# A change to a kernel

A Trainium2 kernel in Tile. Each change is traced through the code before it is run; then its result is given, and at the end why.

## The inputs

From the reference program:

~~~python
D_MODEL = 1024
BATCH = 1
SEQ = 1024
DEPTH = 1
CHUNK = 64
N_PAST_CHUNKS = 8
BAND = (N_PAST_CHUNKS + 1) * CHUNK
ATT_HEADS = 8
ATT_HEAD_DIM = 64
ATT_WIDTH = ATT_HEADS * ATT_HEAD_DIM
MAX_REL = 256
N_REL = 2 * MAX_REL + 1
DN_HEADS = 4
DN_HEAD_DIM = 128
DN_WIDTH = DN_HEADS * DN_HEAD_DIM
CONV_K = 4
D_FF = 4 * D_MODEL
EPS = 1e-6
SPLITS = [ATT_WIDTH, 2 * ATT_WIDTH, 3 * ATT_WIDTH,
          3 * ATT_WIDTH + 3 * DN_WIDTH,
          3 * ATT_WIDTH + 4 * DN_WIDTH,
          3 * ATT_WIDTH + 4 * DN_WIDTH + DN_HEADS]
IN_COLS = 3 * ATT_WIDTH + 4 * DN_WIDTH + 2 * DN_HEADS
kernel_name = "hymba_chunkattn_gdn_hybrid"
_drawn_inputs = setup_inputs
def setup_inputs(seed: int = 0) -> dict:
    key = jax.random.key(seed)
    ks = jax.random.split(key, 16)
    f32 = jnp.float32
    def nrm(k, shape, s):
        return jax.random.normal(k, shape, f32) * s
    x = nrm(ks[0], (BATCH, SEQ, D_MODEL), 1.0)
    mix_norm_gain = 1.0 + nrm(ks[1], (DEPTH, D_MODEL), 0.05)
    w_in = nrm(ks[2], (DEPTH, D_MODEL, IN_COLS), D_MODEL ** -0.5)
    att_q_gain = 1.0 + nrm(ks[3], (DEPTH, ATT_HEAD_DIM), 0.05)
    att_k_gain = 1.0 + nrm(ks[4], (DEPTH, ATT_HEAD_DIM), 0.05)
    rel_bias = nrm(ks[5], (DEPTH, ATT_HEADS, N_REL), 0.2)
    att_out_gain = 1.0 + nrm(ks[6], (DEPTH, ATT_WIDTH), 0.05)
    dn_conv_w = nrm(ks[7], (DEPTH, CONV_K, 3 * DN_WIDTH), CONV_K ** -0.5)
    dn_a_log = jnp.log(jax.random.uniform(ks[8], (DEPTH, DN_HEADS), f32, 1.0, 16.0))
    dt = jnp.exp(jax.random.uniform(ks[9], (DEPTH, DN_HEADS), f32,
                                    float(np.log(1e-3)), float(np.log(1e-1))))
    dn_dt_bias = dt + jnp.log(-jnp.expm1(-dt))
    dn_out_gain = 1.0 + nrm(ks[10], (DEPTH, DN_HEAD_DIM), 0.05)
    w_out = nrm(ks[11], (DEPTH, D_MODEL, D_MODEL), D_MODEL ** -0.5)
    ffn_norm_gain = 1.0 + nrm(ks[12], (DEPTH, D_MODEL), 0.05)
    w_ff1 = nrm(ks[13], (DEPTH, D_MODEL, D_FF), D_MODEL ** -0.5)
    w_ff2 = nrm(ks[14], (DEPTH, D_FF, D_MODEL), D_FF ** -0.5)
    return {"x": x, "mix_norm_gain": mix_norm_gain, "w_in": w_in,
            "att_q_gain": att_q_gain, "att_k_gain": att_k_gain, "rel_bias": rel_bias,
            "att_out_gain": att_out_gain, "dn_conv_w": dn_conv_w, "dn_a_log": dn_a_log,
            "dn_dt_bias": dn_dt_bias, "dn_out_gain": dn_out_gain, "w_out": w_out,
            "ffn_norm_gain": ffn_norm_gain, "w_ff1": w_ff1, "w_ff2": w_ff2}
def setup_inputs(seed=0):
    import zlib
    import numpy as np
    out = dict(_drawn_inputs(seed))
    spreads = {}
    factors = {'dn_out_gain': 2.783, 'att_k_gain': 2.688}
    for name, (base, spread) in spreads.items():
        noise = np.random.default_rng([zlib.crc32(name.encode()), seed]).standard_normal(out[name].shape)
        drawn = base * np.exp(spread * noise) if base else spread * noise
        out[name] = __import__('jax').numpy.asarray(drawn.astype(out[name].dtype))
    for name, factor in factors.items():
        out[name] = (out[name] * factor).astype(out[name].dtype)
    return out
~~~

## The kernel

This version passes the check below. Parts that the changes do not touch are left out, as marked.

~~~python
from contextlib import ExitStack
import concourse.bass as bass
import concourse.tile as tile
from concourse import bass_utils, mybir
from concourse.masks import make_identity
from concourse._compat import with_exitstack
F32 = mybir.dt.float32
F32R = mybir.dt.float32r
AF = mybir.ActivationFunctionType
ALU = mybir.AluOpType
AX = mybir.AxisListType
P = 128
SEQ = 1024
DM = 1024
NKT = DM // P
NT = SEQ // P
TH = 512
TPH = TH // P
ATT_H = 8
ATT_D = 64
MAX_REL = 256
DN_H = 4
CONV_K = 4
DFF = 4 * DM
FB = 512
EPS = 1e-6
NEG = -1.0e30
AQ, AK, AV = 0, 512, 1024
DQ, DK, DV = 1536, 2048, 2560
DG, DAB = 3072, 3584
WIN = 640
N_W = 10
@with_exitstack
def hymba_kernel(
    ctx: ExitStack,
    tc: tile.TileContext,
    x: bass.AP,
    mix_gain: bass.AP,
    w_in: bass.AP,
    q_gain: bass.AP,
    k_gain: bass.AP,
    bias_win: bass.AP,
# ... lines 43 to 46 left out
    dn_gain: bass.AP,
    w_out: bass.AP,
    ffn_gain: bass.AP,
    w_ff1: bass.AP,
    w_ff2: bass.AP,
    out: bass.AP,
):
    nc = tc.nc
    PS = bass.MemoryType.PSUM
    cpool = ctx.enter_context(tc.tile_pool(name="cpool", bufs=1))
    wpool = ctx.enter_context(tc.tile_pool(name="wpool", bufs=N_W))
    pages = ctx.enter_context(tc.tile_pool(name="pages", bufs=2))
    spool = ctx.enter_context(tc.tile_pool(name="spool", bufs=12))
    dram = ctx.enter_context(tc.tile_pool(name="dram", bufs=1, space=bass.MemoryType.DRAM))
    ps_a = ctx.enter_context(tc.tile_pool(name="ps_a", bufs=3, space=PS))
    ps_t = ctx.enter_context(tc.tile_pool(name="ps_t", bufs=2, space=PS))
    ps_o = ctx.enter_context(tc.tile_pool(name="ps_o", bufs=1, space=PS))
    ps_d = ctx.enter_context(tc.tile_pool(name="ps_d", bufs=2, space=PS))
    slots = {"u": 24, "at": 8, "on": 2, "cv": 5, "dk": 8, "kn": 8, "pp": 7, "x": 2, "raw": 2, "jq": 2, "jv": 2, "jg": 2}
    def page(tag, name, dt=F32, w=512):
        if tag in ("wh", "wl"):
            return wpool.tile([P, w], dt, tag=tag, name=name)
        return pages.tile([P, w], dt, tag=tag, name=name, bufs=slots[tag])
    def small(st, name, n):
        return spool.tile([P, 16 if st == "t" else 8], F32, tag="sm" + st, name=name)[:, 0:n]
    def bank(pool, name):
        return pool.tile([P, 512], F32, tag="bk", name=name)
    def b4(ap):
        return ap.rearrange("p (a b) -> p a b", a=4)
    ident = cpool.tile([P, P], F32, name="ident")
    make_identity(nc, ident)
    tri_u = cpool.tile([P, P], F32, name="tri_u")
    tri_s = cpool.tile([P, P], F32, name="tri_s")
    ones = cpool.tile([P, P], F32, name="ones")
# ... lines 81 to 86 left out
    tri_ur = cpool.tile([P, P], F32R, name="tri_ur")
    tri_sr = cpool.tile([P, P], F32R, name="tri_sr")
    nc.vector.tensor_copy(tri_ur, tri_u)
    nc.vector.tensor_copy(tri_sr, tri_s)
    mhalf = cpool.tile([P, 16], F32, name="mhalf")
    nc.gpsimd.memset(mhalf, -0.5)
    def rsqrt(st, ss, n, scale, eps, name):
        v = small(st, name + "_v", n)
        nc.gpsimd.tensor_scalar(v, ss, scale, eps, ALU.mult, ALU.add)
        y = small(st, name + "_y", n)
        nc.gpsimd.tensor_tensor(y, v, mhalf[:, 0:n], ALU.pow)
        t = small(st, name + "_t", n)
        nc.gpsimd.tensor_tensor(t, y, y, ALU.mult)
        nc.gpsimd.tensor_tensor(t, t, v, ALU.mult)
        nc.gpsimd.tensor_scalar(t, t, -0.5, 1.5, ALU.mult, ALU.add)
        r = small(st, name + "_r", n)
        nc.gpsimd.tensor_tensor(r, y, t, ALU.mult)
        return r
    def split(src, hi, lo, hi_eng, lo_eng):
        if hi_eng is nc.scalar:
            nc.scalar.copy(hi, src)
        else:
            hi_eng.tensor_copy(hi, src)
        lo_eng.tensor_tensor(lo, src, hi.bitcast(F32), ALU.subtract)
    lo_turn = [0]
    def load_w(src, name):
        raw = wpool.tile([P, 512], F32, tag="wr", name=name + "_r", bufs=3)
        nc.sync.dma_start(out=raw, in_=src)
        hi = page("wh", name + "_h", F32R)
        lo = page("wl", name + "_l", F32R)
        lo_turn[0] += 1
        split(raw, hi, lo, nc.scalar, nc.gpsimd if lo_turn[0] % 2 else nc.vector)
        return hi, lo
    def mm3(ps, terms):
        n = 3 * len(terms)
        i = 0
        for (ah, al), (bh, bl) in terms:
            for a, b in ((ah, bh), (ah, bl), (al, bh)):
                nc.tensor.matmul(ps, a, b, start=(i == 0), stop=(i == n - 1))
                i += 1
    def norm_group(ts, load, gain, u, name, tag):
        G = len(ts)
        W = G * P
        col = (ts[0] % TPH) * P
        xs = []
        for i in range(0, G, 2):
            n = min(2, G - i)
            nm = f"{name}{ts[i]}"
            ss = small("u", nm + "_ss", 2 * n)
            xp = []
            for q in range(n):
                xp.append(load(ts[i + q]))
                x2 = [page(tag, f"{nm}_{q}{j}") for j in range(2)]
                xs.append(x2)
                nc.scalar.activation(x2[0], xp[q][0], AF.Square, accum_out=ss[:, q:q + 1])
                nc.vector.tensor_tensor_reduce(x2[1], xp[q][1], xp[q][1], 1.0, 0.0, ALU.mult, ALU.add,
                                               ss[:, n + q:n + q + 1])
            st = small("u", nm + "_st", n)
            nc.gpsimd.tensor_tensor(st, ss[:, 0:n], ss[:, n:2 * n], ALU.add)
            r = rsqrt("u", st, n, 1.0 / DM, EPS, nm)
            for q in range(n):
                nc.scalar.mul(xs[i + q][0], xp[q][0], r[:, q:q + 1])
                nc.vector.tensor_scalar(xs[i + q][1], xp[q][1], r[:, q:q + 1], None, ALU.mult)
        per = 4 // G
        for b in range(NKT // per):
            tp = bank(ps_t, f"{name}{ts[0]}_tp{b}")
            for i in range(per):
                k = b * per + i
                for q in range(G):
                    nc.tensor.transpose(tp[:, i * W + q * P:i * W + (q + 1) * P],
                                        xs[q][k // 4][:, (k % 4) * P:(k % 4 + 1) * P], ident)
            for i in range(per):
                k = b * per + i
                src = tp[:, i * W:(i + 1) * W]
                if not isinstance(u[k], tuple):
                    if k % 2:
                        nc.scalar.mul(u[k][:, col:col + W], src, gain[:, k:k + 1])
                    else:
                        nc.vector.tensor_scalar(u[k][:, col:col + W], src, gain[:, k:k + 1], None, ALU.mult)
                    continue
                hi, lo = (h[:, col:col + W] for h in u[k])
                nc.scalar.mul(hi, src, gain[:, k:k + 1])
                nc.vector.scalar_tensor_tensor(lo, src, gain[:, k:k + 1], hi.bitcast(F32),
                                               ALU.mult, ALU.subtract)
    def load_x(t, name):
        xt = [page("kn", f"{name}{j}") for j in range(2)]
        with tc.high_priority():
            for j in range(2):
                nc.sync.dma_start(out=xt[j], in_=x[0, t * P:(t + 1) * P, j * 512:(j + 1) * 512])
        return xt
    def row_load(src, w, name):
        t = cpool.tile([P, w], F32, name=name)
        nc.sync.dma_start(out=t, in_=src.partition_broadcast(P))
        return t
    mgain = cpool.tile([P, NKT], F32, name="mgain")
    nc.sync.dma_start(out=mgain, in_=mix_gain)
    fgain = cpool.tile([P, NKT], F32, name="fgain")
    nc.sync.dma_start(out=fgain, in_=ffn_gain)
    gq = row_load(q_gain, ATT_D, "gq")
    gk = row_load(k_gain, ATT_D, "gk")
    gqk = cpool.tile([P, ATT_D], F32, name="gqk")
    nc.vector.scalar_tensor_tensor(gqk, gq, ATT_D ** -0.5, gk, ALU.mult, ALU.mult)
    again = cpool.tile([P, 4], F32, name="again")
# ... lines 190 to 192 left out
    nc.scalar.activation(nea, nea, AF.Exp)
    nc.vector.tensor_scalar(nea, nea, -1.0, None, ALU.mult)
    cw = cpool.tile([P, 12, CONV_K], F32, name="cw")
    nc.sync.dma_start(out=cw, in_=conv_w)
    nc.vector.tensor_scalar(cw, cw, 0.5, None, ALU.mult)
    dng = cpool.tile([P, 1], F32, name="dng")
    nc.sync.dma_start(out=dng, in_=dn_gain)
    tails = cpool.tile([P, 12, 3], F32, name="tails")
    nc.gpsimd.memset(tails, 0.0)
    wab = cpool.tile([P, NKT, 8], F32, name="wab")
    nc.sync.dma_start(out=wab, in_=w_in[:, DAB:DAB + 8].rearrange("(k p) c -> p k c", p=P))
    wab2 = cpool.tile([P, NKT, 16], F32R, name="wab2")
    split(wab, wab2[:, :, 0:8], wab2[:, :, 8:16], nc.scalar, nc.vector)
    state = [cpool.tile([P, 4, P], F32, name=f"state{i}") for i in range(2)]
    nc.gpsimd.memset(state[0], 0.0)
    qk_dr = {k: dram.tile([NT, P, 512], F32, name=f"{k}_dr") for k in ("qh", "ql", "kh", "kl")}
    v_dr = dram.tile([NT, P, 512], F32, name="v_dr")
    dq_dr = dram.tile([NT, P, 4, P], F32, name="dq_dr")
    dv_dr = dram.tile([NT, P, 4, P], F32, name="dv_dr")
    dg_dr = dram.tile([NT, P, 4, P], F32, name="dg_dr")
    a_dr = dram.tile([NT, P, 512], F32, name="a_dr")
    x_dr = dram.tile([P, 1024], F32, name="x_dr")
    y_dr = dram.tile([P, 1024], F32, name="y_dr")
    kt_dr = dram.tile([NT, P, 512], F32, name="kt_dr")
    h_dr = dram.tile([NT, 2, P, 512], F32, name="h_dr")
    f_dr = dram.tile([DFF // P, P, SEQ], F32, name="f_dr")
    mix = [[None, None] for _ in range(NT)]
    def make_u():
        u = [[(page("u", f"uh{hf}_{k}", F32R), page(("u", "at")[hf], f"ul{hf}_{k}", F32R))
              for k in range(NKT)] for hf in range(2)]
        for hf in range(2):
            norm_group(range(TPH * hf, TPH * hf + TPH), lambda t: load_x(t, f"x{t}"), mgain, u[hf], "u", "dk")
            yield u
    def interleave(*gens):
        done = [0.0] * len(gens)
        live = set(range(len(gens)))
        while live:
            i = min(live, key=lambda k: done[k])
            g, w = gens[i]
            try:
                done[i] += next(g) / w
            except StopIteration:
                live.discard(i)
    def load_block(col, name):
        return [load_w(w_in[k * P:(k + 1) * P, col:col + 512], f"{name}_{k}") for k in range(NKT)]
    def proj_T(u, w, ct, name):
        ps = bank(ps_a, name)
        s = slice(ct * P, (ct + 1) * P)
        mm3(ps, [((w[k][0][:, s], w[k][1][:, s]), u[k]) for k in range(NKT)])
        return ps
    def proj_N(u, w, t, name):
        ps = bank(ps_a, name)
        s = slice(t * P, (t + 1) * P)
        mm3(ps, [((u[k][0][:, s], u[k][1][:, s]), w[k]) for k in range(NKT)])
        return ps
    def silu2(y, dst, name):
        th = page("cv", name + "_th")
        nc.scalar.activation(th, y, AF.Tanh)
        nc.vector.scalar_tensor_tensor(dst, th, 1.0, y, ALU.add, ALU.mult)
    def spill(dst, hf, ct, src):
        nc.sync.dma_start(out=dst[4 * hf:4 * hf + 4, :, ct, :].rearrange("c p t -> p c t"), in_=b4(src))
    def delta_proj(u, col, base, name, dst, res=None):
        w = load_block(col, f"w{name}")
        tl = cpool.tile([P, 4, 3], F32, name=f"tl{name}")
# ... lines 257 to 281 left out
    def gate_proj(u):
        w = load_block(DG, "wg")
        for hf in range(2):
            for ct in range(4):
                n = f"g{hf}{ct}"
                ps = proj_T(u[hf], w, ct, n + "_ps")
                y = page("cv", n + "_y")
                nc.scalar.mul(y, ps, 0.5)
                silu2(y, y, n)
                spill(dg_dr, hf, ct, y)
                yield 5200
    def ab_proj(u):
# ... lines 294 to 301 left out
        ps = bank(ps_o, "abt")
# ... lines 303 to 305 left out
        def s3(ap):
            return ap.rearrange("p (t c) -> p t c", c=4)
        lo, hi, a, b, m, g, e = (cpool.tile([P, 32], F32, name=f"ab_{k}") for k in ("lo", "hi", "a", "b", "m", "g", "e"))
# ... lines 309 to 318 left out
        beta = cpool.tile([P, 32], F32, name="beta")
# ... lines 320 to 325 left out
        edec = cpool.tile([P, 3, 32], F32, name="edec")
        nc.scalar.activation(edec.rearrange("p a b -> p (a b)"), dps[:, 0:96], AF.Exp)
        nbe = cpool.tile([P, 32], F32, name="nbe")
        nc.vector.scalar_tensor_tensor(nbe, beta, -1.0, edec[:, 0, :], ALU.mult, ALU.mult)
        gh = cpool.tile([P, 32], F32R, name="gh")
        gl = cpool.tile([P, 32], F32, name="gl")
        nc.vector.tensor_copy(gh, g)
        nc.vector.tensor_tensor(gl, g, gh.bitcast(F32), ALU.subtract)
        return dict(beta=beta, edec=edec, nbe=nbe, gh=gh.bitcast(F32), gl=gl)
    def att_proj(u, col, kind, res=None):
        w = load_block(col, f"wa{kind}")
        for t in range(NT):
# ... lines 338 to 368 left out
    def bc_mask(m):
        return m.unsqueeze(1).broadcast_to([P, 4, P])
    def bc_row(s):
        return s.unsqueeze(2).broadcast_to([P, 4, P])
    def four(ps, lhs, rhs):
        for h in range(4):
            hs = slice(h * P, (h + 1) * P)
            nc.tensor.matmul(ps[:, hs], lhs(h, hs), rhs(h, hs), start=True, stop=True)
    def four_t(ps, src):
        for h in range(4):
            nc.tensor.transpose(ps[:, h * P:(h + 1) * P], src(h), ident)
    def head(t):
        return lambda h: t[:, h * P:(h + 1) * P]
    def decay(tag, n, ab, h4, msk, lhs, eng):
        g1 = page(tag, n + "g1", F32R)
        g2 = page(tag, n + "g2", F32R)
        eng.tensor_tensor(b4(g1), bc_mask(msk), bc_row(ab["gh"][:, h4]), ALU.mult)
        nc.gpsimd.tensor_tensor(b4(g2), bc_mask(msk), bc_row(ab["gl"][:, h4]), ALU.mult)
        dp = bank(ps_d, n + "d")
        nc.tensor.matmul(dp, lhs, g1, start=True, stop=False)
        nc.tensor.matmul(dp, lhs, g2, start=False, stop=True)
        L = page(tag, n)
        nc.scalar.activation(L, dp, AF.Exp)
        return L
    def sumsq(sq, st, tp, n):
        nc.scalar.activation(sq, tp, AF.Square)
        ss = small(st, n + "_ss", 4)
        nc.vector.tensor_reduce(ss, b4(sq), AX.X, ALU.add)
        return ss
    def delta_prep(dk, ab, res):
        for c in range(NT):
# ... lines 400 to 406 left out
            L = decay("pp", n + "_L", ab, h4, tri_s, tri_ur, nc.vector)
# ... lines 408 to 423 left out
            A = page("pp", n + "_A")
# ... lines 425 to 456 left out
    def delta_merge(c, res):
        n = f"m{c}"
        Xp, Yp, Cp, Ap = (page("pp", n + k) for k in ("_xb", "_yb", "_cb", "_ab"))
        X, Y, C = b4(Xp), b4(Yp), b4(Cp)
        A64 = Ap[64:128, 0:256].rearrange("p (h e) -> p h e", h=4)
        for t in (Xp, Yp, Cp):
            nc.gpsimd.memset(t, 0.0)
        for dst, src in ((X, x_dr), (Y, y_dr)):
            for b in range(4):
                bs = slice(32 * b, 32 * b + 32)
                nc.sync.dma_start(
                    out=dst[bs, :, bs],
                    in_=src[16 * c + 4 * b:16 * c + 4 * b + 4, :].rearrange(
                        "h (r e) -> r h e", e=32))
        asrc = a_dr[c].rearrange("r (h e) -> r h e", h=4)
        for r0, c0 in ((32, 0), (96, 64)):
            nc.sync.dma_start(out=C[r0:r0 + 32, :, c0:c0 + 32], in_=asrc[r0:r0 + 32, :, c0:c0 + 32])
        nc.sync.dma_start(out=A64, in_=asrc[64:128, :, 0:64])
        yield 0
        p1 = bank(ps_d, n + "_p1")
        s1 = page("pp", n + "_s1")
        for c0 in (0, 64):
            for h in range(4):
                nc.tensor.matmul(p1[c0:c0 + 32, 32 * h:32 * h + 32], C[c0:c0 + 64, h, c0:c0 + 32],
                                 Y[c0:c0 + 64, h, c0 + 32:c0 + 64], start=True, stop=True)
            nc.scalar.copy(s1[c0:c0 + 32, 0:128], p1[c0:c0 + 32, 0:128])
        yield 500
        p2 = bank(ps_d, n + "_p2")
        for c0 in (0, 64):
            cs = slice(c0, c0 + 32)
            for h in range(4):
                hs = slice(32 * h, 32 * h + 32)
                nc.tensor.matmul(p2[cs, hs], X[cs, h, cs], s1[cs, hs], start=True, stop=True)
            nc.scalar.mul(Y[cs, :, c0 + 32:c0 + 64], p2[cs, 0:128].rearrange("p (h e) -> p h e", h=4), -1.0)
        yield 500
        tp = bank(ps_d, n + "_tp")
        for h in range(4):
            nc.tensor.transpose(tp[0:64, h * 64:h * 64 + 64], Y[0:64, h, 0:64], ident[0:64, 0:64])
            nc.tensor.matmul(tp[0:64, 256 + h * 64:320 + h * 64], A64[:, h, :], Y[64:128, h, 64:128],
                             start=True, stop=True)
        x1 = s1
        nc.scalar.copy(x1[0:64, :], tp[0:64, :])
        yield 700
        p4 = bank(ps_d, n + "_p4")
        for h in range(4):
            hs = slice(h * 64, h * 64 + 64)
            nc.tensor.matmul(p4[0:64, hs], x1[0:64, hs], x1[0:64, 256 + h * 64:320 + h * 64],
                             start=True, stop=True)
        nc.scalar.mul(Y[0:64, :, 64:128], p4[0:64, 0:256].rearrange("p (h e) -> p h e", h=4), -1.0)
        res[c] = Yp
        yield 400
    def delta_state(c, ab, knTs, Ys, D):
        n = f"c{c}"
        T = "wh" if c + 1 < NT else "jv"
        h4 = slice(4 * c, 4 * c + 4)
        knT = knTs[c]
        S, S2 = state[c % 2], state[(c + 1) % 2]
        dq, dv, dg = (page(k, f"{n}_{k}") for k in ("jq", "jv", "jg"))
        for t, src in ((dq, dq_dr), (dv, dv_dr), (dg, dg_dr)):
            nc.sync.dma_start(out=b4(t), in_=src[c])
        ktail = page("cv", n + "_kt")
        nc.sync.dma_start(out=ktail, in_=kt_dr[c])
        tp = bank(ps_d, n + "_tpv")
        four_t(tp, head(dv))
        vb = page("cv", n + "_vb")
        nc.vector.tensor_tensor(b4(vb), b4(tp), bc_row(ab["beta"][:, h4]), ALU.mult)
        yield 500
        pk = bank(ps_d, n + "_pk")
        four(pk, lambda h, hs: knT[:, hs], lambda h, hs: S[:, h, :])
        rr = page(T, n + "_r")
        for h in range(4):
            hs = slice(h * P, (h + 1) * P)
            nc.vector.scalar_tensor_tensor(
                rr[:, hs], pk[:, hs], ab["nbe"][:, 4 * c + h:4 * c + h + 1], vb[:, hs],
                ALU.mult, ALU.add)
        yield 900
        pvn = bank(ps_d, n + "_pv")
        Y = Ys.pop(c)
        four(pvn, lambda h, hs: Y[:, hs], lambda h, hs: rr[:, hs])
        vn = page(T, n + "_vn")
        nc.scalar.copy(vn, pvn)
        yield 900
        pq = bank(ps_d, n + "_pq")
        four(pq, lambda h, hs: dq[:, hs], lambda h, hs: S[:, h, :])
        o = page("cv", n + "_o")
        nc.vector.tensor_tensor(b4(o), b4(pq), bc_row(ab["edec"][:, 0, h4]), ALU.mult)
        yield 900
        pS = bank(ps_d, n + "_pS")
        four(pS, lambda h, hs: ktail[:, hs], lambda h, hs: vn[:, hs])
        for h in range(4):
            nc.vector.scalar_tensor_tensor(
                S2[:, h, :], S[:, h, :], ab["edec"][:, 2, 4 * c + h:4 * c + h + 1],
                pS[:, h * P:(h + 1) * P], ALU.mult, ALU.add)
        D[c] = dq, dg, vn, o
        yield 900
    def delta_out(c, ab, knTs, D):
        n = f"c{c}"
        T = "wh" if c + 1 < NT else "cv"
        h4 = slice(4 * c, 4 * c + 4)
        knT = knTs[c]
        dq, dg, vn, o = D.pop(c)
        Lt = decay(T, n + "_Lt", ab, h4, tri_u, tri_sr, nc.gpsimd)
        yield 450
        tp = bank(ps_d, n + "_tpq")
        four_t(tp, head(dq))
        nq = rsqrt("c", sumsq(tp, "c", tp, n + "q"), 4, 1.0, EPS, n + "q")
        qs = small("c", n + "_qs", 4)
        nc.gpsimd.tensor_scalar(qs, nq, P ** -0.5, None, ALU.mult)
        q2 = small("c", n + "_q2", 4)
        nc.gpsimd.tensor_tensor(q2, qs, qs, ALU.mult)
        yield 500
        mp = bank(ps_d, n + "_mt")
        four(mp, lambda h, hs: knT[:, hs], lambda h, hs: dq[:, hs])
        att = page(T, n + "_att")
        nc.vector.tensor_tensor(att, mp, Lt, ALU.mult)
        nc.gpsimd.tensor_tensor(b4(att), b4(att), bc_mask(tri_u), ALU.mult)
        yield 900
        po = bank(ps_d, n + "_po")
        four(po, lambda h, hs: att[:, hs], lambda h, hs: vn[:, hs])
        nc.vector.tensor_tensor(o, o, po, ALU.add)
        ss = sumsq(po, "c", o, n)
        nc.gpsimd.tensor_tensor(ss, ss, q2, ALU.mult)
        f = rsqrt("c", ss, 4, 1.0 / P, EPS, n)
        nc.gpsimd.tensor_tensor(f, f, qs, ALU.mult)
        nc.vector.tensor_tensor(b4(o), b4(o), bc_row(f), ALU.mult)
        yield 900
        yield 0
        yield 0
        tp = bank(ps_d, n + "_tpo")
        four_t(tp, head(o))
        bt = page("kn", n + "_bt")
        nc.vector.scalar_tensor_tensor(bt, tp, dng, dg, ALU.mult, ALU.mult)
        mix[c][1] = bt
        yield 500
    def zipped(*gens):
        live = list(gens)
        while live:
            for g in list(live):
                try:
                    yield next(g)
                except StopIteration:
                    live.remove(g)
    def delta_all(ab, knTs):
        Ys, D = {}, {}
        yield from delta_merge(0, Ys)
        for c in range(NT + 1):
            parts = []
            if c < NT:
                parts.append(delta_state(c, ab, knTs, Ys, D))
            if c:
                parts.append(delta_out(c - 1, ab, knTs, D))
            if c + 1 < NT:
                parts.append(delta_merge(c + 1, Ys))
            yield from zipped(*parts)
    def attention(after):
        def bias_page(name):
            b = page("u", name)
            nc.gpsimd.tensor_copy(b[:, 0:1], after[:, 0:1])
            return b
        def load_bias(g):
            old, new = [], []
            for i in range(2):
                b = bias_page(f"biasn{g}{i}")
# ... lines 620 to 622 left out
                nc.gpsimd.memset(b2[0:64, :, 192:256], NEG)
                new.append(b)
            for i in range(4):
                b = bias_page(f"biaso{g}{i}")
                nc.sync.dma_start(out=b[:, 0:384], in_=bias_win[4 * g + i, :, 0:384])
                nc.gpsimd.memset(b[64:128, 0:64], NEG)
                old.append(b)
            return old, new
        def load_keys(g):
            ks = [[None, None] for _ in range(4)]
            for hf in range(2):
                for i in range(4):
                    h = 4 * g + i
                    e, pp = h % 2, h // 2
                    tag = ("on", "wl")[i // 2] if g and not hf else "dk"
                    ks[i][hf] = k = page(tag, f"ks{g}{hf}{i}", F32R)
                    for part, r0 in (("kh", 64 * e), ("kl", 64 - 64 * e)):
                        nc.sync.dma_start(
                            out=b4(k.bitcast(F32))[r0:r0 + 64],
                            in_=qk_dr[part][4 * hf:4 * hf + 4, 64 * e:64 * e + 64,
                                            pp * P:(pp + 1) * P].rearrange("t p c -> p t c"))
            return ks
        keys = [load_keys(0), None]
        bias = [load_bias(0), None]
        vt = []
        for t in range(NT):
            tl = page("wl", f"vt{t}")
            nc.gpsimd.tensor_copy(tl[:, 0:1], after[:, 0:1])
            nc.sync.dma_start(out=tl, in_=v_dr[t])
            vt.append(tl)
        keys[1] = load_keys(1)
        yield 0
        tiles, outs = {}, {}
        def start(g, t):
            n = f"t{g}{t}"
            T = dict(n=n, k0=max(0, t - 4))
# ... lines 659 to 672 left out
            tiles[g, t] = T
        def product(g, T, i, bk, off, ka, kb):
            q, e, pp = T["q"], i % 2, i // 2
            cost = 0
            for hf in range(2):
                a, b = max(ka, 4 * hf), min(kb, 4 * hf + 4)
                if a >= b:
                    continue
                k = keys[g][i][hf]
                o = bk[:, off + (a - ka) * P:off + (b - ka) * P]
                c = slice((a - 4 * hf) * P, (b - 4 * hf) * P)
                es = slice(64 * e, 64 * e + 64)
                nc.tensor.matmul(o, q[:, i * P:(i + 1) * P], k[:, c], start=True, stop=False)
                nc.tensor.matmul(o, q[es, 512 + pp * P:512 + (pp + 1) * P], k[es, c], start=False, stop=True)
                cost += max(214, (b - a) * 107)
            return cost
        def score(g, t, pp):
            T = tiles[g, t]
# ... lines 691 to 722 left out
        def value(g, t, pp):
            T = tiles[g, t]
# ... lines 725 to 761 left out
        def finish(g, t):
            T = tiles.pop((g, t))
            n, sums, po = (T[k] for k in ("n", "sums", "po"))
            tot = small("t", n + "_tot", 4)
            if T["kb"] > T["k0"]:
                nc.vector.tensor_tensor(tot, sums[:, 0:4], sums[:, 4:8], ALU.add)
                nc.vector.reciprocal(tot, tot)
            else:
                nc.vector.reciprocal(tot, sums[:, 4:8])
            if not g:
                outs[t] = page("at", n + "_on")
            o = outs[t]
            nc.vector.tensor_tensor(o[:, g * 256:g * 256 + 256].rearrange("p (h d) -> p h d", d=ATT_D),
                                    po[:, 0:256].rearrange("p (h d) -> p h d", d=ATT_D),
                                    tot.unsqueeze(2).broadcast_to([P, 4, ATT_D]), ALU.mult)
            if g:
                ss = small("t", n + "_oss", 1)
                nc.scalar.activation(po, o, AF.Square, accum_out=ss)
                r = rsqrt("t", ss, 1, 1.0 / 512, EPS, n)
                nc.vector.tensor_scalar(o, o, r, None, ALU.mult)
            return 0
        def turn(t):
            o = outs.pop(t)
            tp = bank(ps_t, f"t{t}_tpo")
            four_t(tp, head(o))
            nc.vector.tensor_tensor(b4(o), b4(tp), bc_row(again), ALU.mult)
            mix[t][0] = o
            return 500
        units = [(g, t, pp) for g in range(2) for t in range(NT) for pp in range(2)]
        lag, late = 1, 2
        for i in range(len(units) + lag + late):
            if i < len(units):
                g, t, pp = units[i]
                if pp == 0:
# ... lines 796 to 798 left out
                yield score(g, t, pp)
            if lag <= i < len(units) + lag:
                g, t, pp = units[i - lag]
                yield value(g, t, pp)
                if pp:
                    yield finish(g, t)
            if i >= lag + late:
                g, t, pp = units[i - lag - late]
                if g and pp:
                    yield turn(t)
    def out_proj():
        hres = [[None, None] for t in range(NT)]
        for j in range(2):
            w = [load_w(w_out[k * P:(k + 1) * P, j * 512:(j + 1) * 512], f"wo{j}_{k}") for k in range(NKT)]
            for t in range(NT):
                n = f"op{j}{t}"
                ps = bank(ps_a, n)
                terms = []
                for g in ((1, 0), (0, 1))[j]:
                    hi = page("pp", f"{n}_h{g}", F32R)
                    lo = page("pp", f"{n}_l{g}", F32R)
                    split(mix[t][g], hi, lo, nc.scalar, nc.vector)
                    for k in range(4):
                        s = slice(k * P, (k + 1) * P)
                        terms.append(((hi[:, s], lo[:, s]), w[4 * g + k]))
                mm3(ps, terms)
                xt = page("jq", n + "_x")
                nc.sync.dma_start(out=xt, in_=x[0, t * P:(t + 1) * P, j * 512:(j + 1) * 512])
                hres[t][j] = page(("dk", "kn")[j], f"h{t}{j}")
                nc.vector.tensor_tensor(hres[t][j], ps, xt, ALU.add)
                if j:
                    for i in range(2):
                        nc.sync.dma_start(out=h_dr[t, i], in_=hres[t][i])
                    if t == 1:
                        xw = [page("x", f"b22w{i}", w=DM) for i in range(2)]
                        b11 = [page(("jv", "jg")[i // 2], f"b11s{i}") for i in range(4)]
                        b21 = [page("u", f"b21s{i}") for i in range(4)]
                        b12 = [page("u", f"b12s{i}") for i in range(4)]
                        b22 = [xw[i // 2][:, (i % 2) * 512:(i % 2 + 1) * 512] for i in range(4)]
                        st = [b11 + b21, b12 + b22]
                        B = dict(b11=uparts(("u",) * 8, "b11"), b21=uparts(("u",) * 8, "b21"))
                    if t:
                        norm_group((t - 1,), lambda t: hres[t], fgain, st[(t - 1) // TPH], "v", "cv")
                    if t == TPH:
                        for i in range(4):
                            usplit(b11[i], B["b11"][i], i)
                        for i in range(4):
                            usplit(b21[i], B["b21"][i], i)
        return st, B, lambda: norm_group((NT - 1,), lambda t: hres[t], fgain, st[1], "v", "cv")
    def uparts(tags, name):
        return [(page(tags[2 * i], f"{name}h{i}", F32R), page(tags[2 * i + 1], f"{name}l{i}", F32R))
                for i in range(4)]
    def usplit(src, hl, i):
        split(src, hl[0], hl[1], nc.scalar, nc.gpsimd if i % 2 else nc.vector)
    def ff1(st, B, rest):
        b11, b21, b12, b22 = st[0][:4], st[0][4:], st[1][:4], st[1][4:]
        pools = ((ps_d, ps_d), (ps_a, ps_a), (ps_t, ps_t), (ps_a, ps_o))
        side, turn = [0], [0]
        def v2(t):
            return t.rearrange("p (k c) -> p k c", k=2)
        def parts(src, name):
            hi = page("wh", name + "_h", F32R)
            lo = page("wl", name + "_l", F32R)
            turn[0] += 1
            split(src, hi, lo, nc.scalar, nc.gpsimd if turn[0] % 2 else nc.vector)
            return hi, lo
        def uop(key):
            if key in B:
# ... lines 867 to 871 left out
            elif key == "b22":
                B[key] = uparts(("at",) * 8, key)
            elif key == "t3":
                w = [page("x", f"t3w{i}", F32R, w=DM) for i in range(2)]
                B[key] = ([(t[:, 0:512], t[:, 512:1024]) for t in w]
                          + [(page(g, f"t3h{g}", F32R), page(g, f"t3l{g}", F32R)) for g in ("jv", "jg")])
            else:
                B[key] = uparts(("u",) * 7 + ("pp",), key)
            for i in range(4):
                if key == "t1":
                    src = b11[i]
                    nc.vector.tensor_tensor(src, b12[i], src, ALU.subtract)
                elif key == "t2":
                    src = b11[i]
                    nc.vector.tensor_tensor(src, b22[i], src, ALU.subtract)
                elif key == "t3":
                    src = b12[i]
                    nc.vector.tensor_tensor(src, b22[i], src, ALU.subtract)
                elif key == "t4":
                    src = b21[i]
                    nc.vector.tensor_tensor(src, b11[i], src, ALU.subtract)
                else:
                    src = b22[i]
                usplit(src, B[key][i], i)
            return B[key]
        for sb in range(DFF // FB):
            def lw(tag, name, k, c):
                t = page(tag, f"{name}_{sb}")
                c0 = sb * FB + c * 256
                nc.sync.dma_start(out=v2(t), in_=w_ff1[k * P:(k + 2) * P, c0:c0 + 256].rearrange(
                    "(k p) c -> p k c", p=P))
                return t
            a11 = [lw("pp", f"wa11{i}", 2 * i, 0) for i in range(2)]
            a12 = [lw("cv", f"wa12{i}", 4 + 2 * i, 0) for i in range(2)]
            a21 = [lw("pp", f"wa21{i}", 2 * i, 1) for i in range(2)]
            a22 = [lw("cv", f"wa22{i}", 4 + 2 * i, 1) for i in range(2)]
            s1 = []
            def product(name, prep, key):
                n = f"{name}_{sb}"
                side[0] = (side[0] + 1) % 4
                ps = [bank(p, f"{n}{q}") for q, p in enumerate(pools[side[0]])]
                bop = uop(key)
                for i in range(2):
                    ah, al = parts(prep(i), f"{n}a{i}")
                    for k in range(2):
                        bh, bl = bop[2 * i + k]
                        for q in range(2):
                            s = slice(k * 256 + q * P, k * 256 + (q + 1) * P)
                            for m, (l, r) in enumerate(((ah, bh), (ah, bl), (al, bh))):
                                nc.tensor.matmul(ps[q], l[:, s], r, start=(i + k + m == 0),
                                                 stop=(i + k == 2 and m == 2))
                return ps
            def emit(t, q, fh, th):
                if q:
                    nc.scalar.activation(t, t, AF.Relu)
                    nc.gpsimd.tensor_tensor(t, t, t, ALU.mult)
                else:
                    nc.vector.scalar_tensor_tensor(t, t, 0.0, t, ALU.max, ALU.mult)
                nc.sync.dma_start(out=f_dr[sb * 4 + fh * 2 + q, :, th * TH:(th + 1) * TH], in_=t)
            def prep5(i):
                t = wpool.tile([P, 512], F32, tag="wr", name=f"ws1{i}_{sb}", bufs=3)
                nc.vector.tensor_tensor(t, a21[i], a22[i], ALU.add)
                s1.append(t)
                return t
            def prep6(i):
                nc.vector.tensor_tensor(s1[i], s1[i], a11[i], ALU.subtract)
                return s1[i]
            def prep3(i):
                nc.vector.tensor_tensor(a12[i], a12[i], s1[i], ALU.subtract)
                return a12[i]
            def prep7(i):
                nc.gpsimd.tensor_tensor(a21[i], a11[i], a21[i], ALU.subtract)
                return a21[i]
            y1 = [page("jq", f"z1{q}_{sb}") for q in range(2)]
            y5 = [page("raw", f"z5{q}_{sb}", w=516)[:, 0:512] for q in range(2)]
            ps = product("q1", lambda i: a11[i], "b11")
            for q in range(2):
                nc.scalar.copy(y1[q], ps[q])
            if not sb:
                rest()
            ps = product("q2", lambda i: a12[i], "b21")
            for q in range(2):
                t = page("on", f"z11{q}_{sb}")
                nc.vector.tensor_tensor(t, y1[q], ps[q], ALU.add)
                emit(t, q, 0, 0)
            ps = product("q5", prep5, "t1")
            for q in range(2):
                nc.scalar.copy(y5[q], ps[q])
            ps = product("q6", prep6, "t2")
            for q in range(2):
                nc.vector.tensor_tensor(y1[q], y1[q], ps[q], ALU.add)
                nc.gpsimd.tensor_tensor(y5[q], y5[q], y1[q], ALU.add)
            ps = product("q3", prep3, "b22")
            for q in range(2):
                t = page("on", f"z12{q}_{sb}")
                nc.vector.tensor_tensor(t, y5[q], ps[q], ALU.add)
                emit(t, q, 0, 1)
            ps = product("q7", prep7, "t3")
            for q in range(2):
                nc.vector.tensor_tensor(y1[q], y1[q], ps[q], ALU.add)
                nc.vector.tensor_tensor(y5[q], y5[q], ps[q], ALU.add)
                emit(y5[q], q, 1, 1)
            ps = product("q4", lambda i: a22[i], "t4")
            for q in range(2):
                nc.vector.tensor_tensor(y1[q], y1[q], ps[q], ALU.subtract)
                emit(y1[q], q, 1, 0)
    def ff2():
        NK = 4
        hres = [[page(("dk", "kn")[j], f"r{t}{j}") for j in range(2)] for t in range(NT)]
        for t in range(NT):
            for j in range(2):
                nc.sync.dma_start(out=hres[t][j], in_=h_dr[t, j])
        y2, y3 = ([hres[q][j] for q in range(TPH)] for j in range(2))
        y4, y5 = ([hres[TPH + q][j] for q in range(TPH)] for j in range(2))
        yw = [page("x", f"y1_{q}", w=DM) for q in range(2)]
        y1 = [yw[q // 2][:, (q % 2) * 512:(q % 2 + 1) * 512] for q in range(TPH)]
        y6 = [page("at", f"y6_{q}") for q in range(TPH)]
        y7 = [page("at", f"y7_{q}") for q in range(TPH)]
        for q in range(TPH):
            nc.gpsimd.tensor_tensor(y3[q], y3[q], y5[q], ALU.subtract)
        pools = ((ps_a, ps_a, ps_a, ps_o), (ps_t, ps_t, ps_d, ps_d))
        side, turn = [0], [0]
        def parts(src, name):
            hi = page("wh", name + "_h", F32R)
            lo = page("wl", name + "_l", F32R)
            turn[0] += 1
            split(src, hi, lo, nc.scalar, nc.gpsimd if turn[0] % 3 == 0 else nc.vector)
            return hi, lo
        def product(name, prep):
            side[0] ^= 1
            ps = [bank(p, f"{name}{q}") for q, p in enumerate(pools[side[0]])]
            for i in range(NK):
                a, b = prep(i)
                ah, al = parts(a, f"{name}a{i}")
                bh, bl = parts(b, f"{name}b{i}")
                for q in range(TPH):
                    s = slice(q * P, (q + 1) * P)
                    for m, (l, r) in enumerate(((ah, bh), (ah, bl), (al, bh))):
                        nc.tensor.matmul(ps[q], l[:, s], r, start=(i == 0 and m == 0),
                                         stop=(i == NK - 1 and m == 2))
            return ps
        def add(x, ps, op=ALU.add):
            for q in range(TPH):
                nc.vector.tensor_tensor(x[q], x[q], ps[q], op)
        def store(x, j, half):
            for q in range(TPH):
                t = half * TPH + q
                nc.sync.dma_start(out=out[0, t * P:(t + 1) * P, j * 512:(j + 1) * 512], in_=x[q])
        nb = DFF // (2 * NK * P)
        for kb in range(nb):
# ... lines 1022 to 1024 left out
            def ld(tag, name, src):
                t = page(tag, f"{name}_{kb}")
                nc.sync.dma_start(out=t, in_=src)
                return t
            def fq(name, k, half):
                return ld("u", name, f_dr[k, :, half * TH:(half + 1) * TH])
            def wq(tag, name, k, j):
                return ld(tag, name, w_ff2[k * P:(k + 1) * P, j * 512:(j + 1) * 512])
# ... lines 1033 to 1046 left out
            def accumulate(y, ps, op=ALU.add):
                for q in range(TPH):
                    if kb == 0 and y in (y1, y6, y7):
                        nc.scalar.copy(y[q], ps[q])
                    else:
                        nc.vector.tensor_tensor(y[q], y[q], ps[q], op)
            def merge(eng, y, z):
                for q in range(TPH):
                    eng.tensor_tensor(y[q], y[q], z[q], ALU.add)
            def prep5(i):
                t = page(("jq", "jv")[i // 2], f"s1{i}_{kb}")
                nc.vector.tensor_tensor(t, a21[i], a22[i], ALU.add)
                s1.append(t)
                nc.gpsimd.tensor_tensor(b11[i], b12[i], b11[i], ALU.subtract)
                return t, b11[i]
            def prep3(i):
                nc.vector.tensor_tensor(s1[i], s1[i], a11[i], ALU.subtract)
                nc.vector.tensor_tensor(a12[i], a12[i], s1[i], ALU.subtract)
                return a12[i], b22[i]
            def prep6(i):
                nc.gpsimd.tensor_tensor(b11[i], b22[i], b11[i], ALU.subtract)
                return s1[i], b11[i]
            def prep7(i):
                nc.vector.tensor_tensor(a21[i], a11[i], a21[i], ALU.subtract)
                nc.gpsimd.tensor_tensor(b12[i], b22[i], b12[i], ALU.subtract)
                return a21[i], b12[i]
            def prep4(i):
                nc.gpsimd.tensor_tensor(b21[i], b11[i], b21[i], ALU.subtract)
                return a22[i], b21[i]
# ... lines 1076 to 1095 left out
            if last:
                store(y4, 0, 1)
    def chained(*gens):
        for g in gens:
            yield from g
# ... lines 1101 to 1103 left out
    for _ in delta_proj(u, DK, 4, "dk", None, dk):
        pass
    ab = ab_proj(u)
    knT, after = [], []
# ... lines 1108 to 1114 left out
_INS = ["x", "mix_norm_gain", "w_in", "att_q_gain", "att_k_gain", "rel_bias", "att_out_gain",
        "dn_conv_w", "dn_a_log", "dn_dt_bias", "dn_out_gain", "w_out", "ffn_norm_gain",
        "w_ff1", "w_ff2"]
_OUTS = [((1, 1024, 1024), "float32")]
# ... lines 1119 to 1134 left out
def kernel(**inputs):
# ... lines 1136 to 1142 left out
    for name in _INS:
        a = _np.ascontiguousarray(_layout(name, _np.asarray(inputs[name])))
        arrays[f"in_{name}_dram"] = a
        args.append(nc.dram_tensor(f"in_{name}_dram", a.shape, _mybir.dt.from_np(a.dtype), kind="ExternalInput").ap())
    for i, (shape, dtype) in enumerate(_OUTS):
        dt = _mybir.dt.from_np(_np.dtype(dtype))
        args.append(nc.dram_tensor(f"out_{i}_dram", shape, dt, kind="ExternalOutput").ap())
# ... lines 1150 to 1155 left out
~~~

## The check

Each version is built for the chip and then run in the instruction-level simulator with its race detector on. The run must end, and the outputs must be finite and agree with the reference within bounds. A version can fail by a data race, a semaphore race, a deadlock, NaN or inf, wrong values, a read of memory that it has not written, or a refusal by the build. The simulator fills memory that was never written with NaN and refuses most reads of bytes that still belong to an earlier tile. Tile gives a tile its slot at its first write; tiles of one tag take their slots in the order in which the code first writes them, while other ready work may be reordered; a deadlock over slots is found when the kernel is built.

## Change 1, to the kernel above

~~~diff
--- before.py
+++ after.py
@@ -125,9 +125,9 @@
                 nc.tensor.matmul(ps, a, b, start=(i == 0), stop=(i == n - 1))
                 i += 1
     def norm_group(ts, load, gain, u, name, tag):
+        norm_turn(ts, norm_rows(ts, load, name, tag), gain, u, name)
+    def norm_rows(ts, load, name, tag):
         G = len(ts)
-        W = G * P
-        col = (ts[0] % TPH) * P
         xs = []
         for i in range(0, G, 2):
             n = min(2, G - i)
@@ -147,6 +147,11 @@
             for q in range(n):
                 nc.scalar.mul(xs[i + q][0], xp[q][0], r[:, q:q + 1])
                 nc.vector.tensor_scalar(xs[i + q][1], xp[q][1], r[:, q:q + 1], None, ALU.mult)
+        return xs
+    def norm_turn(ts, xs, gain, u, name):
+        G = len(ts)
+        W = G * P
+        col = (ts[0] % TPH) * P
         per = 4 // G
         for b in range(NKT // per):
             tp = bank(ps_t, f"{name}{ts[0]}_tp{b}")
@@ -837,14 +842,18 @@
                         b22 = [xw[i // 2][:, (i % 2) * 512:(i % 2 + 1) * 512] for i in range(4)]
                         st = [b11 + b21, b12 + b22]
                         B = dict(b11=uparts(("u",) * 8, "b11"), b21=uparts(("u",) * 8, "b21"))
-                    if t:
+                    if 0 < t < NT - 1:
                         norm_group((t - 1,), lambda t: hres[t], fgain, st[(t - 1) // TPH], "v", "cv")
                     if t == TPH:
                         for i in range(4):
-                            usplit(b11[i], B["b11"][i], i)
+                            split(b11[i], *B["b11"][i], nc.scalar, nc.vector)
                         for i in range(4):
-                            usplit(b21[i], B["b21"][i], i)
-        return st, B, lambda: norm_group((NT - 1,), lambda t: hres[t], fgain, st[1], "v", "cv")
+                            split(b21[i], *B["b21"][i], nc.scalar, nc.vector)
+        rows = [((t,), norm_rows((t,), lambda t: hres[t], "v", g)) for t, g in ((NT - 2, "cv"), (NT - 1, "on"))]
+        def rest():
+            for ts, xs in rows:
+                norm_turn(ts, xs, fgain, st[1], "v")
+        return st, B, rest
     def uparts(tags, name):
         return [(page(tags[2 * i], f"{name}h{i}", F32R), page(tags[2 * i + 1], f"{name}l{i}", F32R))
                 for i in range(4)]
@@ -947,9 +956,9 @@
             ps = product("q1", lambda i: a11[i], "b11")
             for q in range(2):
                 nc.scalar.copy(y1[q], ps[q])
+            ps = product("q2", lambda i: a12[i], "b21")
             if not sb:
                 rest()
-            ps = product("q2", lambda i: a12[i], "b21")
             for q in range(2):
                 t = page("on", f"z11{q}_{sb}")
                 nc.vector.tensor_tensor(t, y1[q], ps[q], ALU.add)
~~~

### Trace

1. Hunks in order.
- Hunk 1 makes `norm_group` a wrapper over `norm_rows` and `norm_turn`. `norm_rows` touches pages of the passed tag and the "smu" smalls.
- Hunk 2 ends `norm_rows` with `return xs`. `norm_turn` recomputes `G`, `W` and `col`, takes banks of `ps_t`, and writes columns of `u`.
- Hunk 3 skips the in-loop norm at t = 7 and moves every lo half of the `b11` and `b21` splits to VectorE. It calls `norm_rows` for t = 6 on "cv" and t = 7 on "on" at the end of `out_proj`, and defines `rest` as two `norm_turn` calls.
- Hunk 4 moves `rest()` from before product q2 to after it, ahead of the two z11 adds. It touches `ps_t`, "on" and the q2 banks.

2. Hunks 1 and 2: does any name go missing across the cut? `norm_rows` uses `ts, load, name, tag, G`, and `W` and `col` are not read in it. `norm_turn` uses `ts, xs, gain, u, name` and computes the rest. For `make_u` with a range of four, G = 4, W = 512, col = 0 and per = 1, so eight banks are turned as before. For one row, G = 1, W = 128, per = 4, giving two banks per row. Nothing is lost by the cut itself.

3. Hunk 3, coverage of rows: does each token tile still get normalised once? In the j = 1 pass, t = 1 does row 0, t = 4 does row 3, and t = 6 does row 5. At t = 7 the test `0 < t < NT - 1` is false. Rows 6 and 7 are in `rows`. `norm_turn` puts them at col (6 % 4)·128 = 256 and (7 % 4)·128 = 384 of `st[1]`, which is `b12 + b22`. All eight rows are covered, each in its own columns.

4. Hunk 3, the split calls: `split(b11[i], *B["b11"][i], nc.scalar, nc.vector)` unpacks a (hi, lo) pair from `uparts` into `hi, lo`. ScalarE copies to hi and VectorE subtracts into lo; all are SBUF pages. At t = 4 rows 0 to 3 have been turned just before. The operands are legal and written first.

5. Hunk 3, `norm_rows` inputs: `hres[6]` and `hres[7]` are written by the adds inside the loop, before the new calls. Each call writes six "smu" smalls (ss, st, v, y, t, r), twelve for two calls against `bufs=12`. All are dead once the two scalings have run, so no wait from the smalls reaches `rest`.

6. Tag "cv" after the change. It has 5 slots. The code's order of first writes is v6 pages 0 and 1, then `a12` two, then `a22` two. The sixth, `a22[1]`, must wait for v6 page 0, whose last readers are the transposes in `rest`. Is `a22[1]` needed before those? q1 reads `a11` and q2 reads `a12`; `a22` is first read by `prep5` in q5, after `rest`. This tag alone therefore closes no cycle, provided the transposes in `rest` can run.

7. Tag "on" after the change. `slots` gives `"on": 2`. `norm_rows((7,), …, "on")` makes pages v7_0 and v7_1, which fill both slots. Earlier holders come from `load_keys(1)` and are attention keys, done before `out_proj` needs its mixes. The next "on" tile in code order is z11 q = 0 at `t = page("on", f"z11{q}_{sb}")`, first written by `nc.vector.tensor_tensor(t, y1[q], ps[q], ALU.add)`. It can have a slot only when v7_0 or v7_1 is released, hence after the transposes of row 7 in `norm_turn((7,), …)`. The question becomes whether those transposes can run before the z11 adds.

8. Hunk 4, the banks. `pools = ((ps_d, ps_d), (ps_a, ps_a), (ps_t, ps_t), (ps_a, ps_o))` and `side = [0]`. In sb = 0, q1 sets side to 1 and takes two banks of `ps_a`. q2 sets side to 2 and takes two banks of `ps_t`. That pool has `bufs=2`, and `bank` uses the single tag "bk". q2's first matmuls thus own both `ps_t` slots.
Who reads q2's `ps[0]` and `ps[1]`? Only the two z11 adds, which now come after `rest()` in the code. Before the move, `rest` asked for its banks ahead of q2.

9. Following `rest` at sb = 0. Its first act is `tp = bank(ps_t, "v6_tp0")`, first written by a transpose. It comes after q2's two banks in that tag, so it needs q2's `ps[0]` released. The release needs z11 q = 0 to have run. By step 7, z11 q = 0 needs an "on" slot, held by v7_0 and v7_1 until row 7 has been transposed. Row 7's transposes come behind v6_tp0 and v6_tp1 in the same tag and need a `ps_t` bank themselves.
The cycle is: v6_tp0 waits for q2's bank, q2's bank waits for the z11 q = 0 add, that add waits for a v7 page, and the v7 page waits for v7_tp0 and v7_tp1, which queue behind v6_tp0.

10. Can reordering open it? Vector work that is ready may move ahead of `rest`'s evacuations, and this would have freed the bank if z11 had a free slot. It has none: there are two slots and two live v7 tiles. Could the v7 tiles get their slots later than z11? Their first writes, the Square activation and `tensor_tensor_reduce`, stand earlier in the code, and first writes within a tag keep that order. Could v6_tp0 take its bank ahead of q2? Again the tag order forbids it, since q2's matmuls are written first. Could v7 be released without a transpose? The transposes in `norm_turn` are its last readers.

11. Could a spare `ps_t` bank exist? `ps_t` has exactly two. PSUM is 8 banks per partition, as the Trainium skill states, and the pools take 3 + 2 + 1 + 2 = 8, so the count is whole and each 2 KiB tile is one bank. Both belong to q2.

12. Remaining place: the unseen lines of `uop` and `out_proj`'s callers. The q2 operand is key "b21", already in `B`, so `uop` returns at once under `if key in B`, whatever its hidden lines hold. The left-out lines of `ff1` sit inside `uop` and do not reach the z11 adds.

13. Weighing. Names, columns, splits and the "cv" order raise no finding that stops the run by itself. The moved `rest()` forms a wait cycle between the two `ps_t` banks of q2 and the two "on" slots of row 7. It is certain on every schedule and is met in slot allocation, before any value is computed. The forecast is that the build should report a deadlock over slots.

Verdict before the run: it deadlocks (chance of passing: 3 in 100).

### Result

The version deadlocked.

~~~text
DeadlockException: Deadlock detected!
Tile wa221_0_7829 (needed by I-7830, InstDMACopy from kernel.py::910) is waiting for a slot of tag 'cv' of pool 'pages' (bufs=5); all of that tag's slots are held by v6_00_7778, v6_01_7779, wa120_0_7819, wa121_0_7821, wa220_0_7827.
Tile z110_0_7941 (needed by I-7942, InstTensorTensor from kernel.py::964) is waiting for a slot of tag 'on' of pool 'pages' (bufs=2); all of that tag's slots are held by v7_00_7797, v7_01_7798.
Tile v6_tp0_7905 (needed by I-7906, InstMatmult from kernel.py::161) is waiting for a slot of tag 'bk' of pool 'ps_t' (bufs=2); all of that tag's slots are held by q2_00_7871, q2_01_7872.
If the tiles on a line above must be live at the same time, raise bufs= for their tag or give some of them another tag.
  line 1159, in kernel: with _tile.TileContext(nc, schedule_with_timeline_sim=True) as tc:
~~~

## Trying a fix

Step 9 found this cycle: `v6_tp0` wants a `ps_t` bank held by `q2_00`/`q2_01`, and `z110_0` an "on" slot held by `v7_00`/`v7_01`. `wa221_0` on "cv" merely waits behind, as in step 6. The repair turns rows 6 and 7 through `ps_a`, keeping the moved `rest()`.

~~~diff
--- before.py
+++ after.py
@@ -149,5 +149,5 @@
                 nc.vector.tensor_scalar(xs[i + q][1], xp[q][1], r[:, q:q + 1], None, ALU.mult)
         return xs
-    def norm_turn(ts, xs, gain, u, name):
+    def norm_turn(ts, xs, gain, u, name, pool=ps_t):
         G = len(ts)
         W = G * P
@@ -155,5 +155,5 @@
         per = 4 // G
         for b in range(NKT // per):
-            tp = bank(ps_t, f"{name}{ts[0]}_tp{b}")
+            tp = bank(pool, f"{name}{ts[0]}_tp{b}")
             for i in range(per):
                 k = b * per + i
@@ -853,5 +853,5 @@
         def rest():
             for ts, xs in rows:
-                norm_turn(ts, xs, fgain, st[1], "v")
+                norm_turn(ts, xs, fgain, st[1], "v", ps_a)
         return st, B, rest
     def uparts(tags, name):
~~~

`ps_a` has three banks. q1 holds two until its copies into `y1`, which need nothing from `rest`, so the four turn banks can rotate there and free v6 and v7. q2 keeps `ps_t` until z11 gets its "on" slot. q5 takes `ps_a` and `ps_o` only afterwards. PSUM stays at eight banks. The remaining risk is a second wait in the left-out `uop` lines, though their order after `rest` is unchanged, so a pass is likely. Chance of passing: 88 in 100.

The patched version passed the check.

The pass confirms that with the turns of rows 6 and 7 on `ps_a` the wait cycle is gone. It does not test any other pool; the patched version was not run on a chip. The patch cures the fault for the check and keeps the moved `rest()` and row 7 in "on". It gives up `ps_t` for these four turn banks, which now share the three of `ps_a` with q1. The forecast leaned partly on the left-out `uop` lines.

## Why change 1 failed

The check states the rule that decides the case: a tile gets its slot at its first write, and within a tag the first writes keep the code's order. Before the change `rest()` stood ahead of q2, so its banks in `ps_t` came before q2's. Row 7 was in "cv" and not in "on", so no z11 tile needed a slot held by row 7.

On a chip. The build stops while the instructions are being ordered, so no program exists and nothing reaches a chip.

The trace in hindsight. The forecast was right. Step 9 decided it, resting on steps 7 and 8, and step 10 ruled out that reordering opens the cycle; the result bears this out. Step 6's count of the five "cv" slots also agrees with the message. One detail of steps 7 and 9, that an "on" slot is freed only after all the transposes of row 7, is too strong: `xs[q][k // 4]` makes v7_tp0 the only reader of v7's page 0 and v7_tp1 the only reader of page 1, so the first "on" slot needs v7_tp0 alone. As v7_tp0 queues behind v6_tp0, the cycle stands. Step 8 holds, and so does step 7 apart from that detail. Step 12 rested partly on left-out lines, since the body under `if key in B` is not printed; the cycle does not need it. The patched version took the turn banks from another pool and passed, which agrees with steps 8 and 9.

To carry over. When a call that takes slots of a small tag is moved behind another user of that tag, list who holds each slot, what releases it, and whether that release itself needs a slot that the moved call frees.
